# A change to a kernel

A Trainium2 kernel in raw Bass for eight cores. Each change is traced through the code before it is run; then its result is given, and at the end why.

## The inputs

From the reference program:

~~~python
D_MODEL = 1024
BATCH = 1
SEQ = 1024
DEPTH = 1
HEAD_DIM = 64
N_Q_HEADS = 8
N_KV_HEADS = 2
Q_PER_KV = N_Q_HEADS // N_KV_HEADS
ATTN_WIDTH = N_Q_HEADS * HEAD_DIM
KV_WIDTH = N_KV_HEADS * HEAD_DIM
WINDOW = 128
BLOCK = 128
ROPE_THETA = 500000.0
ROT_DIM = HEAD_DIM // 4
POOL_WINDOWS = (2, 4, 8, 16)
N_POOL_GROUPS = len(POOL_WINDOWS)
POOL_WIDTH = D_MODEL - ATTN_WIDTH
POOL_GROUP_WIDTH = POOL_WIDTH // N_POOL_GROUPS
MIX_WIDTH = ATTN_WIDTH + POOL_WIDTH
IN_PROJ_WIDTH = ATTN_WIDTH + 2 * KV_WIDTH + POOL_WIDTH
D_FF = 2816
FFN_RESIDUAL_WEIGHT = 0.5
LN_EPS = 1e-5
DEEPNORM_ALPHA = (2.0 * DEPTH) ** 0.25
DEEPNORM_BETA = (8.0 * DEPTH) ** -0.25
N_SUBLAYERS = 3
ADA_WIDTH = 3 * N_SUBLAYERS * D_MODEL
NEG_INF = -1e30
kernel_name = "hymba_swa_sink_multiscale_pool_macaron_deepnorm_adaln"
_drawn_inputs = setup_inputs
def setup_inputs(seed: int = 0) -> dict:
    key = jax.random.key(seed)
    ks = jax.random.split(key, 24)
    L, D = DEPTH, D_MODEL
    def nrm(k, shape, scale):
        return jax.random.normal(k, shape, jnp.float32) * scale
    v_cols = jnp.ones((IN_PROJ_WIDTH,), jnp.float32).at[
        ATTN_WIDTH + KV_WIDTH:ATTN_WIDTH + 2 * KV_WIDTH].set(DEEPNORM_BETA)
    return {
        "x": nrm(ks[0], (BATCH, SEQ, D), 1.0),
        "c": nrm(ks[1], (BATCH, D), 1.0),
        "w_ada": nrm(ks[2], (L, D, ADA_WIDTH), 0.1 * D ** -0.5),
        "b_ada": nrm(ks[3], (L, ADA_WIDTH), 0.01),
        "ffn1_w1": nrm(ks[4], (L, D, D_FF), D ** -0.5),
        "ffn1_w3": nrm(ks[5], (L, D, D_FF), D ** -0.5),
        "ffn1_w2": nrm(ks[6], (L, D_FF, D), DEEPNORM_BETA * D_FF ** -0.5),
        "ln1_g": 1.0 + nrm(ks[7], (L, D), 0.05),
        "ln1_b": nrm(ks[8], (L, D), 0.05),
        "w_in": nrm(ks[9], (L, D, IN_PROJ_WIDTH), D ** -0.5) * v_cols,
        "b_in": nrm(ks[10], (L, IN_PROJ_WIDTH), 0.01),
        "attn_sinks": nrm(ks[11], (L, N_Q_HEADS), 0.5),
        "w_pool": nrm(ks[12], (L, N_POOL_GROUPS, POOL_GROUP_WIDTH, POOL_GROUP_WIDTH), POOL_GROUP_WIDTH ** -0.5),
        "pool_scale": 1.0 + nrm(ks[13], (L, POOL_WIDTH), 0.1),
        "w_out": nrm(ks[14], (L, MIX_WIDTH, D), DEEPNORM_BETA * MIX_WIDTH ** -0.5),
        "b_out": nrm(ks[15], (L, D), 0.01),
        "ln2_g": 1.0 + nrm(ks[16], (L, D), 0.05),
        "ln2_b": nrm(ks[17], (L, D), 0.05),
        "ffn2_w1": nrm(ks[18], (L, D, D_FF), D ** -0.5),
        "ffn2_w3": nrm(ks[19], (L, D, D_FF), D ** -0.5),
        "ffn2_w2": nrm(ks[20], (L, D_FF, D), DEEPNORM_BETA * D_FF ** -0.5),
        "ln3_g": 1.0 + nrm(ks[21], (L, D), 0.05),
        "ln3_b": nrm(ks[22], (L, D), 0.05),
    }
def setup_inputs(seed=0):
    import zlib
    import numpy as np
    out = dict(_drawn_inputs(seed))
    spreads = {}
    factors = {'b_ada': 8.0, 'b_in': 21.408, 'attn_sinks': 30.059, 'b_out': 7.036}
    for name, (base, spread) in spreads.items():
        noise = np.random.default_rng([zlib.crc32(name.encode()), seed]).standard_normal(out[name].shape)
        drawn = base * np.exp(spread * noise) if base else spread * noise
        out[name] = __import__('jax').numpy.asarray(drawn.astype(out[name].dtype))
    for name, factor in factors.items():
        out[name] = (out[name] * factor).astype(out[name].dtype)
    return out
~~~

## The kernel

This version passes the check below. Parts that the changes do not touch are left out, as marked.

~~~python
import concourse.bass as bass
from concourse import mybir
from contextlib import ExitStack
NCORES = 8
P = 128
D = 1024
S = 1024
KC = D // P
H = 512
FF = 2816
BLOCKS = FF // (2 * P)
HEAD = 64
NH = 8
PER_KV = 4
IN_W = 1280
WIN = (2, 4, 8, 16)
ALPHA = 2.0 ** 0.25
EPS = 1e-5
PREV, OWN = 0, 1
ZA, ZB, ZC = BLOCKS, BLOCKS + 1, BLOCKS + 2
G0 = BLOCKS + 3
PANELS = G0 + BLOCKS
Z_COLS = {ZA: (0, 512), ZB: (512, 512), ZC: (1024, 256)}
Z_K, Z_V, Z_Q = 0, 128, 512
Z_POOL = (256, 384, 1024, 1152)
Z_PREV_W = 768
GATINGS = [(b, tile) for b in range(BLOCKS - 2) for tile in (PREV, OWN)]
GATINGS += [(b, tile) for tile in (PREV, OWN) for b in (BLOCKS - 2, BLOCKS - 1)]
E2 = len(GATINGS)
FIRST = 2
FRONT = 2 * FIRST
BUSY = range(FIRST, BLOCKS - 2)
GROUPS = H // P
EARLY = 4
SH1, SC1, GT1, SH2, SC2, GT2, SH3, SC3, GT3 = range(9)
LAST_W2 = (2 * BLOCKS - 2, 2 * BLOCKS - 1)
LATE = (GT1, SH2, SC2, GT2, SH3, SC3, GT3)
GATES = (GT1, GT2, GT3)
PIECES = EARLY + 2 * len(LATE)
def unit_half(a):
    return LATE[(a - EARLY) // 2], (a - EARLY) % 2
def pieces_of(unit):
    return EARLY + 2 * (LATE.index(unit) + 1)
TAKE = {
    ("A", 2, 0): 4, ("A", 3, 1): 2, ("A", 4, 1): 2, ("A", 4, 2): 4, ("A", 5, 0): 1, ("A", 5, 1): 2, ("A", 5, 2): 2, ("A", 6, 0): 3, ("A", 6, 2): 3,
    ("A", 7, 1): 2, ("A", 8, 0): 3, ("A", 8, 1): 1, ("A", 8, 2): 3, ("T", 0): 5, ("T", 1): 2, ("T", 4): 1, ("B", 0): 2, ("B", 1): 3,
    ("B", 2): 3, ("C", 2, 0): 1, ("C", 2, 1): 1, ("C", 3, 1): 1, ("C", 4, 0): 1, ("C", 9, 0): 2, ("C", 9, 1): 2,
}
PLACES = [("A", b, n) for b in BUSY for n in range(3)] + [("T", n) for n in range(5)] + [("B", n) for n in range(7)]
PLACES += [("C", b, n) for b in range(BLOCKS) for n in range(2)] + [("E", 0)]
def taken(place):
    before = sum(TAKE.get(p, 0) for p in PLACES[:PLACES.index(place)])
    return [(EARLY + n // GROUPS, n % GROUPS) for n in range(before, before + TAKE.get(place, 0))]
def completed(place):
    at = PLACES.index(place)
    return [a for a, g in taken(PLACES[at - 1]) if g == GROUPS - 1] if at > 0 else []
SPREAD_AT = {11: (0, 0), 12: (0, 1)}
LOADS = (
    "d0 w2 d1 w3 a4 d2 w4 w5 d3 a5 w6 d4 a6 a7 d5 a8 a9 d6 w7 w8 d7 w9 a10 d8 w10 a11 d9 a12 "
    "a13 d10 z0 z1 z2 o0 a14 o1 a15 g0 g1 g2 g3 d11 g4 d12 g5 g6 d13 a16 d14 g7 d15 g8 d16 g9 d17 d18 "
    "g10 d19 l0 a17"
)
KINDS = {"a": ("ada", 0), "w": ("w", 0), "z": ("w", ZA), "g": ("w", G0), "d": ("w2", 0), "o": ("wo", 0), "l": ("last", 0)}
def stream():
    order = [("ada", 0), ("ada", 1), ("w", 0), ("ada", 2), ("ada", 3), ("w", 1)]
    for load in LOADS.split():
        kind, base = KINDS[load[0]]
        order.append((kind, base + int(load[1:])))
    return order
RAW, HIGH = 6, 2
ORDER = stream()
STREAM = [what for what in ORDER if what[0] != "w2"]
PLACE = {what: n for n, what in enumerate(STREAM)}
QUARTERED = (PLACE["ada", EARLY - 1],)
def given_back(what):
    kind, x = what
    if kind == "wo":
        return E2 + 5
    if kind == "last":
        return E2 + 6 + BLOCKS
    if kind == "w":
        return GATINGS.index((x, 1)) if x < BLOCKS else E2 + 1 + x - ZA if x < G0 else E2 + 6 + x - G0
    if x < EARLY:
        return -1
    where = next(p for p in PLACES if (x, GROUPS - 1) in taken(p))
    return {"A": 2 * where[1], "T": E2 - 4 + where[1], "B": E2 + 1 + where[1] / 2, "C": E2 + 6 + where[1], "E": PANELS}[where[0]]
def assign():
    slots, holds, before = [], [None] * RAW, []
    for n, what in enumerate(STREAM):
        s = n if n < RAW else min(range(RAW), key=lambda s: (given_back(STREAM[holds[s]]), holds[s]))
        slots.append(s)
        before.append(holds[s])
        holds[s] = n
    return slots, before, min(holds, key=lambda n: given_back(STREAM[n]))
SLOT, BEFORE, LAST_FREE = assign()
USE = [SLOT[:n].count(SLOT[n]) + 1 for n in range(len(STREAM))]
V_BADA, V_G1, V_B1, V_G2, V_B2, V_BOUT, V_PS = 0, 72, 80, 88, 96, 104, 112
NV = 116
T_ID, T_OWN, T_OWN_T, T_PREV_T, T_ROPE, T_FLAG, T_NEG = 0, 128, 256, 384, 512, 576, 577
NT = 578
U1, U2P, U2O, U3 = 0, 8, 12, 16
def above(eng, sem, n):
    if n > 0:
        eng.wait_ge(sem, n)
def layer(nc, t, o_out):
    f32, f32r, u32 = mybir.dt.float32, mybir.dt.float32r, mybir.dt.uint32
    ALU, ACT, AX = mybir.AluOpType, mybir.ActivationFunctionType, mybir.AxisListType
    cur = [(nc.sbuf_base + 31) // 32 * 32]
    def at(name, shape, dtype, offset=None):
        size = 4
        for x in shape[1:]:
            size *= x
        if offset is None:
            offset = cur[0]
            cur[0] += (size + 31) // 32 * 32
        return nc.alloc_sbuf_tensor_at(name, shape, dtype, offset=offset)
    raw_at = cur[0]
    raw = [at(f"raw{s}", [P, KC, H], f32) for s in range(RAW)]
    piece = [at(f"piece{s}", [P, GROUPS, D], f32, raw_at + s * KC * H * 4) for s in range(RAW)]
    low = [at(f"low{s}", [P, KC, H], f32r, raw_at + s * KC * H * 4) for s in range(RAW)]
    last_low = at("last_low", [P, GROUPS, D], f32r, raw_at + SLOT[PLACE["last", 0]] * KC * H * 4)
    high = [at(f"high{s}", [P, KC, H], f32r) for s in range(HIGH)]
    mixed = at("mixed", [P, KC, P], f32, cur[0])
    u_hi = at("u_hi", [P, 2, KC, P], f32r)
    u_lo = at("u_lo", [P, 2, KC, P], f32r)
    h = [at(f"h{i}", [P, D], f32) for i in range(2)]
    tmp = at("tmp", [P, D], f32)
    turned = tmp.rearrange("p (k n) -> p k n", n=P)
    gate = at("gate", [P, D], f32)
    c_row = at("c_row", [P, D], f32)
    c_one = tmp[0:1, :]
    g3_row, b3_row = (piece[SLOT[LAST_FREE]][0:1, i] for i in range(2))
    gated = at("gated", [P, 2, 2 * P], f32)
    gt_hi = [at(f"gt_hi{i}", [P, 2, P], f32r) for i in range(2)]
    gt_lo = [at(f"gt_lo{i}", [P, 2, P], f32r) for i in range(2)]
    tables = at("tables", [P, NT], f32)
    vec = at("vec", [P, NV], f32)
    ones = at("ones", [P, P], f32)
    mods = at("mods", [P, 9 * KC], f32)
    coef = at("coef", [P, 3, 2, KC], f32)
    keep = at("keep", [P, 2, 2, KC], f32)
    sinks = at("sinks", [P, 2 * NH], f32)
    stats = at("stats", [P, 18], f32)
    small = at("small", [P, 8 + 2 * 28 + KC], f32)
    warm = small[:, 5:6]
    mean_var, var_eps, half_pow, rstd = small[:, 0:2], small[:, 2:3], small[:, 3:4], small[:, 4:5]
    row_max, neg_max, sink_sh, sink_exp, row_sum, denom, recip = (
        [small[:, 8 + 28 * kv + 4 * i:12 + 28 * kv + 4 * i] for kv in range(2)] for i in range(7))
    neg_sinks = sinks[:, NH:]
    over = cur[0]
    w2_raw = [at(f"w2_raw{s}", [P, 2, D], f32) for s in range(2)]
    w2_lo = [at(f"w2_lo{s}", [P, 2, D], f32r, over + s * 2 * D * 4) for s in range(2)]
    w2_hi = [at(f"w2_hi{s}", [P, 2, D], f32r) for s in range(2)]
    end = cur[0]
    cur[0] = over
    z_own = at("z_own", [P, IN_W], f32)
    z_prev = at("z_prev", [P, Z_PREV_W], f32)
# ... lines 158 to 165 left out
    own_part = probs.rearrange("p t c n -> p (t c n)")
    cur[0] = max(cur[0], end)
    assert cur[0] <= nc.sbuf_usable_end, (cur[0], nc.sbuf_usable_end)
    ident = tables[:, T_ID:T_ID + P]
    z = (z_prev, z_own)
    ctx = ExitStack()
    with ctx:
        ps = ctx.enter_context(nc.psum_tensor("ps", [P, 8, H], f32))
        def sem(name):
            return ctx.enter_context(nc.semaphore(name))
# ... lines 176 to 179 left out
        high_ok, low_ok = sem("high_ok"), sem("low_ok")
        w2h_ok, w2l_ok = sem("w2h_ok"), sem("w2l_ok")
        ada_sum, mod_ok, coef_ok = sem("ada_sum"), sem("mod_ok"), sem("coef_ok")
        spread_done, gate_ok = sem("spread_done"), sem("gate_ok")
        x_t, u32_ok, uh_ok, u_ready = sem("x_t"), sem("u32_ok"), sem("uh_ok"), sem("u_ready")
        up_done, silu_ok, g_ok, t_done, gh_ok, gl_ok, down_done = (sem(n) for n in (
            "up_done", "silu_ok", "g_ok", "t_done", "gh_ok", "gl_ok", "down_done"))
        part_done, gated_sum, ln_in, ln_stat, ln_mv, ln_var, ln_rstd, n_ok, nt_done = (sem(n) for n in (
            "part_done", "gated_sum", "ln_in", "ln_stat", "ln_mv", "ln_var", "ln_rstd", "n_ok", "nt_done"))
        z_done, z_ok, rope_part, rope_ok, kt_done, kt_ok, qt_done, qt_ok = (sem(n) for n in (
            "z_done", "z_ok", "rope_part", "rope_ok", "kt_done", "kt_ok", "qt_done", "qt_ok"))
        diff_done, diff_ok, pool_done, pooled_ok = (sem(n) for n in ("diff_done", "diff_ok", "pool_done", "pooled_ok"))
        sink_ok, sc_done, prev_ok, sel_ok, max_ok, neg_ok, sd_ok, exp_ok, den_ok, rec_ok, prob_ok = (sem(n) for n in (
            "sink_ok", "sc_done", "prev_ok", "sel_ok", "max_ok", "neg_ok", "sd_ok", "exp_ok", "den_ok", "rec_ok", "prob_ok"))
        pt_done, pt_ok, pv_done, attn_ok, turned_ok = (sem(n) for n in ("pt_done", "pt_ok", "pv_done", "attn_ok", "turned_ok"))
        res_t, res_ok, keep_ok = sem("res_t"), sem("res_ok"), sem("keep_ok")
        rows_done = sem("rows_done")
        last_in, centred, out_ok, stored = sem("last_in"), sem("centred"), sem("out_ok"), sem("stored")
        UP, TR = 4, 6
        def up_bank(e):
            return UP + (e if e < FRONT else e % 2)
        def tr_bank(e):
            return 2 + e if e < 2 else TR + e % 2
        def tick(w, q):
            return 4 * w + q + 1
        halves, parts = (slice(0, H), slice(H, D)), (slice(0, H), slice(H, H + 2 * P), slice(H + 2 * P, D))
        PARTS = [list(zip(cols, banks)) for cols, banks in ((halves, (0, 1)), (halves, (2, 3)), (parts, (4, 5, 1)), (parts, (2, 3, 0)))]
        PARTS_BEFORE = [sum(len(p) for p in PARTS[:l]) for l in range(5)]
        def part_of(cols, bank):
            return ps[:, bank, 0:cols.stop - cols.start]
        NORM_BANKS = ((0, 1), (6, 7), (6, 7), (6, 7))
        RES_BANKS = {1: (6, 7), 2: (0, 1)}
        def w2_raw_of(v):
            return piece[SLOT[PLACE["last", 0]]][:, 2 * LAST_W2.index(v):2 * LAST_W2.index(v) + 2] if v in LAST_W2 else w2_raw[v % 2]
        def w2_lo_of(v):
            return last_low[:, 2 * LAST_W2.index(v):2 * LAST_W2.index(v) + 2] if v in LAST_W2 else w2_lo[v % 2]
        def step(e):
            if e < E2:
                return 0, GATINGS[e][0], GATINGS[e][1], GATINGS[e][0]
            return 1, e - E2, OWN, G0 + e - E2
        def panel_used(w):
            if w < BLOCKS:
                return up_done, GATINGS.index((w, OWN)) + 1
            if w < G0:
                return z_done, {ZA: 3, ZB: 4, ZC: 5}[w]
            return up_done, E2 + w - G0 + 1
        def down_through(e):
            if e < E2 and GATINGS[e][0] == BLOCKS - 1:
                return part_done, PARTS_BEFORE[GATINGS[e][1] + 1]
            return down_done, e + 1 - sum(b == BLOCKS - 1 for b, _ in GATINGS[:e])
        def w2_used(v):
            return down_through(GATINGS.index((v, OWN)) if v < BLOCKS else E2 + v - BLOCKS)
        def used(n):
            kind, x = STREAM[n]
            return {"w": panel_used(x), "wo": (part_done, PARTS_BEFORE[2] + 1 + 2 * x), "ada": (ada_sum, GROUPS * (x + 1))}[kind]
        def landed(eng, n, q):
            if n in QUARTERED:
                eng.wait_ge(raw_in[SLOT[n]][q], 16 * USE[n])
            else:
                eng.wait_ge(raw_in[SLOT[n]][0], 16 * USE[n])
        def width(w):
            return Z_COLS[w][1] if w in Z_COLS else H
        def low_part(eng, w, q0, q1):
            s = SLOT[PLACE["w", w]]
            for q in range(q0, q1):
                eng.wait_ge(high_ok, tick(w, q))
                k, n = slice(2 * q, 2 * q + 2), width(w)
                eng.tensor_tensor(low[s][:, k, 0:n], raw[s][:, k, 0:n], high[w % HIGH][:, k, 0:n].bitcast(f32),
                                  ALU.subtract).then_inc(low_ok, 1)
        block = ctx.enter_context(nc.Block())
        @block.sync
        def _(sp):
            def load(n):
                kind, x = STREAM[n]
                if BEFORE[n] is not None:
                    sp.wait_ge(*used(BEFORE[n]))
                dst = raw[SLOT[n]]
                if kind == "last":
                    for v in LAST_W2:
                        sp.dma_start(w2_raw_of(v), t["down"][1, v - BLOCKS]).then_inc(last_w2_in, 16)
                    return
                if kind == "ada":
                    dst, src = piece[SLOT[n]], t["ada"][x]
                elif kind == "wo":
# ... lines 264 to 271 left out
                if n in QUARTERED:
                    for q in range(GROUPS):
                        rows = src.shape[1] // GROUPS
                        part = slice(q * rows, (q + 1) * rows)
                        sp.dma_start(dst[:, part], src[:, part]).then_inc(raw_in[SLOT[n]][q], 16)
                else:
                    sp.dma_start(dst[:, :, :], src).then_inc(raw_in[SLOT[n]][0], 16)
            def load_w2(v):
                if v == BLOCKS:
                    sp.wait_ge(pv_done, 2)
                elif v >= 2 and v != BLOCKS + 1:
                    sp.wait_ge(*w2_used(v - 2))
                sp.dma_start(w2_raw[v % 2][:, :, :], t["down"][v // BLOCKS, v % BLOCKS]).then_inc(w2_in[v % 2], 16)
# ... lines 285 to 295 left out
            for half, cols in enumerate(halves):
                sp.wait_ge(out_ok, half + 1)
                sp.dma_start(o_out[:, cols], h[1][:, cols]).then_inc(stored, 16)
            sp.wait_ge(stored, 32)
        @block.gpsimd
        def _(pool):
            pool.memset(ones[:, :], 1.0).then_inc(ones_ok, 1)
            pool.memset(half_pow, -0.5).then_inc(ones_ok, 1)
            def rows(dst, name, landed):
                pool.dma_start(dst, t[name].broadcast_to([P, t[name].shape[1]])).then_inc(landed, 16)
            pool.wait_ge(ada_sum, EARLY * GROUPS)
            rows(sinks[:, 0:NH], "sinks", sinks_in)
            def power(l):
                pool.wait_ge(ln_var, l + 1)
                pool.tensor_tensor(rstd, var_eps, half_pow, ALU.pow).then_inc(ln_rstd, 1)
# ... lines 311 to 322 left out
        def _(pe):
            def panel_product(out, w, tile, k0, k1, base=None, per=2, first=False, last=KC - 1):
                hs, ls, n = w % HIGH, SLOT[PLACE["w", w]], width(w)
                for k in range(k0, k1):
                    if k % 2 == 0 and first:
                        pe.wait_ge(low_ok, tick(w, k // 2))
                    if base is not None and k % per == 0:
                        pe.wait_ge(u_ready, base + k // per + 1)
                    x_h, x_l = u_hi[:, tile, k], u_lo[:, tile, k]
                    pe.matmul(out, x_h, high[hs][:, k, 0:n], start=(k == 0), stop=False)
                    pe.matmul(out, x_h, low[ls][:, k, 0:n], start=False, stop=False)
                    mm = pe.matmul(out, x_l, high[hs][:, k, 0:n], start=False, stop=(k == last))
                return mm
            def bank(e):
                return ps[:, up_bank(e)]
            def up(e, k0=0, k1=KC, base=None):
                f, i, tile, w = step(e)
                if k0 == 0:
                    pe.wait_ge(g_ok, e - 3 if e < FRONT + 2 else e - 1)
                mm = panel_product(bank(e), w, tile, k0, k1, base, first=tile == PREV or f == 1)
                if k1 == KC:
                    mm.then_inc(up_done, 1)
                    return mm
            def gated_transposes(e):
                pe.wait_ge(g_ok, e + 1)
                if e >= 2:
                    pe.wait_ge(gl_ok, e - 1)
                if e in SPREAD_AT:
                    pe.wait_ge(gate_ok, 2 * SPREAD_AT[e][0] + SPREAD_AT[e][1] + 1)
                for j in range(2):
                    mm = pe.transpose(ps[:, tr_bank(e), j * P:(j + 1) * P], gated[:, e % 2, j * P:(j + 1) * P], ident)
                mm.then_inc(t_done, 1)
            def down(e):
                f, i, tile, w = step(e)
                v = BLOCKS * f + i
                s, last = v % 2, i == BLOCKS - 1
                pe.wait_ge(gl_ok, e + 1)
                pe.wait_ge(w2l_ok, 2 * v + 2)
                for cols, at_bank in PARTS[tile if f == 0 else 3]:
                    out = part_of(cols, at_bank)
                    for j in range(2):
                        pe.matmul(out, gt_hi[e % 2][:, j], w2_hi[s][:, j, cols], start=(i == 0 and j == 0), stop=False)
                        pe.matmul(out, gt_hi[e % 2][:, j], w2_lo_of(v)[:, j, cols], start=False, stop=False)
                        mm = pe.matmul(out, gt_lo[e % 2][:, j], w2_hi[s][:, j, cols], start=False, stop=(last and j == 1))
                    if last:
                        mm.then_inc(part_done, 1)
                if not last:
                    mm.then_inc(down_done, 1)
            def spread(g, half, out):
                unit = GATES[g]
                pe.wait_ge(mod_ok, 2 * (pieces_of(unit) - 1 + half))
                for c in range(KC // 2):
                    k = unit * KC + KC // 2 * half + c
                    mm = pe.transpose(ps[:, out, c * P:(c + 1) * P], mods[:, k:k + 1].broadcast_to([P, P]), ident)
                mm.then_inc(spread_done, 1)
            def norm_transposes(l, tile):
                for k in range(KC):
                    if k % 4 == 0:
                        pe.wait_ge(n_ok, 2 * l + k // 4 + 1)
                    mm = pe.transpose(ps[:, NORM_BANKS[l][k // 4], k % 4 * P:(k % 4 + 1) * P], h[tile][:, k * P:(k + 1) * P], ident)
                    if k % 4 == 3:
                        mm.then_inc(nt_done, 1)
            def residual_transposes(l):
                for half in range(2):
                    pe.wait_ge(turned_ok, 8 * (l - 1) + 4 * half + 4)
                    for c in range(4):
                        mm = pe.transpose(ps[:, RES_BANKS[l][half], c * P:(c + 1) * P], turned[:, 4 * half + c], ident)
                    mm.then_inc(res_t, 1)
            def stay_busy(out, n):
                for _ in range(n):
                    pe.matmul(ps[:, out], ident, tables[:, 0:H], start=True, stop=True)
            pe.wait_ge(ones_ok, 2)
            pe.wait_ge(c_in, 16)
# ... lines 396 to 443 left out
            def project(w, tile, out, k0=0, k1=KC, base=None):
                mm = panel_product(ps[:, out, 0:width(w)], w, tile, k0, k1, base, first=tile == PREV or w in (ZB, ZC))
                if k1 == KC:
                    mm.then_inc(z_done, 1)
# ... lines 448 to 455 left out
            norm_transposes(1, OWN)
            project(ZA, PREV, 4, 6, KC, U2P)
            project(ZA, OWN, 0, base=U2O)
            project(ZB, OWN, 1, 0, 4)
            pe.wait_ge(rope_ok, 2)
            for tile in range(2):
                mm = pe.transpose(ps[:, 2, tile * P:(tile + 1) * P], z[tile][:, Z_K:Z_K + P], ident)
            mm.then_inc(kt_done, 1)
            project(ZB, OWN, 1, 4, KC)
            pe.wait_ge(z_ok, 1)
            project(ZC, OWN, 4)
            pe.wait_ge(kt_ok, 1)
            stay_busy(2, 2)
            pe.wait_ge(rope_ok, 3)
            for c in range(PER_KV):
                mm = pe.transpose(ps[:, 3, c * P:(c + 1) * P], z_own[:, Z_Q + c * P:Z_Q + (c + 1) * P], ident)
            mm.then_inc(qt_done, 1)
            def out_product(part, ks, first, last):
                cols, out = part[0], part_of(*part)
                j = cols.start // H
                n = PLACE["wo", j]
                landed(pe, n, 0)
                for k in ks:
                    mm = pe.matmul(out, mixed[:, k], raw[SLOT[n]][:, k, cols.start - j * H:cols.stop - j * H],
                                   start=(first and k == ks[0]), stop=(last and k == ks[-1]))
                return mm
            def scores(kv):
                rows = slice(kv * HEAD, (kv + 1) * HEAD)
                above(pe, sel_ok, kv)
                for c in range(PER_KV):
                    mm = pe.matmul(ps[:, c // 2, c % 2 * 2 * P:(c % 2 + 1) * 2 * P], q_t[rows, c],
                                   k_t[rows].rearrange("p t n -> p (t n)"), start=True, stop=True)
                mm.then_inc(sc_done, 1)
            def prob_transposes(kv):
                pe.wait_ge(prob_ok, kv + 1)
                for c in range(PER_KV):
                    mm = pe.transpose(ps[:, TR + kv, c * P:(c + 1) * P], probs[:, kv, c], ident)
                mm.then_inc(pt_done, 1)
            def values(kv):
                rows = slice(kv * HEAD, (kv + 1) * HEAD)
                pe.wait_ge(pt_ok, 2 * kv + 2)
                for tile in (OWN, PREV):
                    v = z[tile][:, Z_V + kv * HEAD:Z_V + (kv + 1) * HEAD]
                    mm = pe.matmul(ps[rows, 2], v, pt[:, tile].rearrange("p c n -> p (c n)"), start=(tile == OWN), stop=(tile == PREV))
                mm.then_inc(pv_done, 1)
            def pool_group(tile, g):
                c0 = Z_POOL[g] - (IN_W - Z_PREV_W if tile == PREV and g >= 2 else 0)
                return z[tile][:, c0:c0 + P]
            pe.wait_ge(qt_ok, 1)
# ... lines 505 to 509 left out
                for tile in range(2):
                    mm = pe.matmul(ps[:, 2, g * P:(g + 1) * P], pool_group(tile, g), window[:, tile, g],
                                   start=(tile == 0), stop=(tile == 1))
            mm.then_inc(diff_done, 1)
            scores(1)
            pe.wait_ge(diff_ok, 1)
            for g in range(4):
                mm = pe.matmul(ps[:, 3, g * P:(g + 1) * P], w_pool[:, g], diff_t[:, g], start=True, stop=True)
            mm.then_inc(pool_done, 1)
            pe.wait_ge(res_ok, 2)
            prob_transposes(0)
            pe.wait_ge(pooled_ok, 4)
            out_product(PARTS[2][0], (4, 5, 6, 7), True, False)
            values(0)
            prob_transposes(1)
            spread(1, 0, 3)
            pe.wait_ge(sel_ok, 2)
            spread(1, 1, 0)
            values(1)
            for part in PARTS[2][1:]:
                out_product(part, (4, 5, 6, 7), True, False)
            pe.wait_ge(attn_ok, 2)
            for part in PARTS[2]:
                out_product(part, (0, 1, 2, 3), False, True).then_inc(part_done, 1)
            stay_busy(2, 2)
            norm_transposes(2, OWN)
            stay_busy(2, 1)
            for e in range(E2, E2 + BLOCKS):
                i = e - E2
                up(e, 0, 4, U3 if i == 0 else None)
                if i > 0:
                    gated_transposes(e - 1)
                up(e, 4, KC, U3 if i == 0 else None)
                if i == 0:
                    residual_transposes(2)
                else:
                    pe.wait_ge(res_ok, 4)
                    down(e - 1)
# ... lines 548 to 551 left out
            pe.wait_ge(last_in, 32)
            pe.wait_ge(gate_ok, 6)
            for row, first_bank in ((g3_row, UP), (b3_row, TR)):
                for half, cols in enumerate(halves):
                    mm = pe.matmul(ps[:, first_bank + half], ones[0:1, :], row[:, cols], start=True, stop=True)
                mm.then_inc(rows_done, 1)
        @block.scalar
        def _(act):
            def high_part(w, q0, q1):
                n, width_w = PLACE["w", w], width(w)
                if w >= HIGH and q0 == 0:
                    act.wait_ge(*panel_used(w - HIGH))
                for q in range(q0, q1):
                    landed(act, n, q)
                    k = slice(2 * q, 2 * q + 2)
                    act.activation(high[w % HIGH][:, k, 0:width_w], raw[SLOT[n]][:, k, 0:width_w], ACT.Copy).then_inc(high_ok, 1)
            def w2_high(v, j):
                if j == 0:
                    if v in LAST_W2:
                        act.wait_ge(last_w2_in, 32)
                    else:
                        act.wait_ge(w2_in[v % 2], 16 * (v // 2 + 1))
                    if v >= 2:
                        act.wait_ge(*w2_used(v - 2))
                act.activation(w2_hi[v % 2][:, j], w2_raw_of(v)[:, j], ACT.Copy).then_inc(w2h_ok, 1)
            def silu(e):
                act.wait_ge(up_done, e + 1)
                if e >= 2:
                    act.wait_ge(t_done, e - 1)
                act.activation(gated[:, e % 2], ps[:, up_bank(e), 0:2 * P], ACT.Silu).then_inc(silu_ok, 1)
            def gated_high(e):
                act.wait_ge(t_done, e + 1)
                if e >= 2:
                    act.wait_ge(*down_through(e - 2))
                src = ps[:, tr_bank(e), 0:2 * P].rearrange("p (j n) -> p j n", j=2)
                act.activation(gt_hi[e % 2][:, :, :], src, ACT.Copy).then_inc(gh_ok, 1)
            def modulate(l):
                sub = 1 + l // 2
                act.wait_ge(coef_ok, 3 * sub)
                if l == 1:
                    act.wait_ge(z_done, 1)
                for k in range(KC):
                    if k % 4 == 0:
                        act.wait_ge(nt_done, 2 * l + k // 4 + 1)
                    act.activation(tmp[:, k * P:(k + 1) * P], ps[:, NORM_BANKS[l][k // 4], k % 4 * P:(k % 4 + 1) * P], ACT.Identity,
                                   bias=coef[:, sub, 1, k:k + 1], scale=coef[:, sub, 0, k:k + 1]).then_inc(u32_ok, 1)
            def residual(l):
                act.wait_ge(keep_ok, 5)
                act.wait_ge(u_ready, (U2O, U3)[l - 1] + KC // 2)
                for k in range(KC):
                    act.activation(turned[:, k], ps[:, NORM_BANKS[l][k // 4], k % 4 * P:(k % 4 + 1) * P], ACT.Identity,
                                   bias=keep[:, l - 1, 1, k:k + 1], scale=keep[:, l - 1, 0, k:k + 1]).then_inc(turned_ok, 1)
            def residual_store(l):
                for half in range(2):
                    act.wait_ge(res_t, 2 * (l - 1) + half + 1)
                    act.activation(h[0][:, half * H:(half + 1) * H], ps[:, RES_BANKS[l][half]], ACT.Copy).then_inc(res_ok, 1)
            def gate_store(g, half, bank):
                act.wait_ge(spread_done, 2 * g + half + 1)
                if g > 0:
                    act.wait_ge(gated_sum, PARTS_BEFORE[g + 1])
                act.activation(gate[:, half * H:(half + 1) * H], ps[:, bank], ACT.Copy,
                               scale=1.0 if GATES[g] == GT2 else 0.5).then_inc(gate_ok, 1)
            def spread_gate(e):
                if e in SPREAD_AT:
                    gate_store(*SPREAD_AT[e], TR + e % 2)
            def load_table(func):
                act.wait_ge(ones_ok, 2)
                act.activation(warm, ones[:, 0:1], func).then_inc(warm_ok, 1)
# ... lines 620 to 682 left out
            act.wait_ge(kt_done, 1)
            act.activation(k_t[:, :, :], ps[:, 2, 0:2 * P].rearrange("p (t n) -> p t n", t=2), ACT.Copy).then_inc(kt_ok, 1)
            act.wait_ge(qt_done, 1)
            act.activation(q_t[:, :, :], ps[:, 3].rearrange("p (c n) -> p c n", c=PER_KV), ACT.Copy).then_inc(qt_ok, 1)
            def pooled():
                act.wait_ge(pool_done, 1)
                for g in range(4):
                    act.activation(mixed[:, 4 + g], ps[:, 3, g * P:(g + 1) * P], ACT.Copy, scale=vec[:, V_PS + g:V_PS + g + 1]).then_inc(pooled_ok, 1)
            def prev_scores(kv):
                act.wait_ge(sc_done, kv + 1)
                src = ps[:, 0:2].rearrange("p b (c k) -> p (b c) k", c=2)[:, :, 0:P]
                act.activation(probs[:, kv], src, ACT.Identity, bias=tables[:, T_NEG:T_NEG + 1],
                               scale=tables[:, T_FLAG:T_FLAG + 1]).then_inc(prev_ok, 1)
            def exps(kv):
                act.wait_ge(neg_ok, kv + 1)
                for c in range(PER_KV):
                    act.activation(probs[:, kv, c], probs[:, kv, c], ACT.Exp, bias=neg_max[kv][:, c:c + 1], scale=HEAD ** -0.5,
                                   accum_out=row_sum[kv][:, c:c + 1]).then_inc(exp_ok, 1)
                act.wait_ge(sd_ok, kv + 1)
                act.activation(sink_exp[kv], sink_sh[kv], ACT.Exp).then_inc(exp_ok, 1)
            def attended(kv):
                rows = slice(kv * HEAD, (kv + 1) * HEAD)
                act.wait_ge(pv_done, kv + 1)
                act.activation(mixed[rows, 0:PER_KV], ps[rows, 2].rearrange("p (c n) -> p c n", c=PER_KV), ACT.Copy).then_inc(attn_ok, 1)
            prev_scores(0)
            residual_store(1)
            act.wait_ge(diff_done, 1)
            act.activation(diff_t[:, :, :], ps[:, 2].rearrange("p (g n) -> p g n", g=4), ACT.Copy).then_inc(diff_ok, 1)
            exps(0)
            prev_scores(1)
# ... lines 713 to 715 left out
            attended(0)
            gate_store(1, 0, 3)
            gate_store(1, 1, 0)
            high_part(G0, 0, 1)
            attended(1)
            high_part(G0, 1, 4)
            high_part(G0 + 1, 0, 4)
            modulate(2)
            residual(2)
            for e in range(E2, E2 + BLOCKS):
                i = e - E2
                silu(e)
                for j in range(2):
                    w2_high(BLOCKS + i, j)
                if i + 2 < BLOCKS:
                    high_part(G0 + i + 2, 0, 2)
                if i == 0:
                    residual_store(2)
                gated_high(e)
                if i + 2 < BLOCKS:
                    high_part(G0 + i + 2, 2, 4)
            for half in range(2):
                gate_store(2, half, (1, UP + 1)[half])
        @block.vector
        def _(dve):
            def w2_low(v, j0, j1):
                for j in range(j0, j1):
                    dve.wait_ge(w2h_ok, 2 * v + j + 1)
                    dve.tensor_tensor(w2_lo_of(v)[:, j], w2_raw_of(v)[:, j], w2_hi[v % 2][:, j].bitcast(f32), ALU.subtract).then_inc(w2l_ok, 1)
            def gate_product(e):
                dve.wait_ge(silu_ok, e + 1)
                dve.tensor_tensor(gated[:, e % 2], gated[:, e % 2], ps[:, up_bank(e), 2 * P:4 * P], ALU.mult).then_inc(g_ok, 1)
            def gated_low(e):
                dve.wait_ge(gh_ok, e + 1)
                src = ps[:, tr_bank(e), 0:2 * P].rearrange("p (j n) -> p j n", j=2)
                dve.tensor_tensor(gt_lo[e % 2][:, :, :], src, gt_hi[e % 2][:, :, :].bitcast(f32), ALU.subtract).then_inc(gl_ok, 1)
            def ada(a, g0=0, g1=GROUPS):
                n = PLACE["ada", a]
                for g in range(g0, g1):
                    if a < EARLY:
                        out = coef[:, 0, g // 2, 2 * a + g % 2:2 * a + g % 2 + 1]
                    else:
                        k = unit_half(a)[0] * KC + GROUPS * unit_half(a)[1] + g
                        out = mods[:, k:k + 1]
                    landed(dve, n, g)
                    row = piece[SLOT[n]][:, g]
                    dve.scalar_tensor_tensor(row, row, 1.0, c_row[:, :], ALU.mult, ALU.mult, accum_out=out).then_inc(ada_sum, 1)
            def ada_store(a):
                dve.wait_ge(ada_sum, GROUPS * (a + 1))
                if a < EARLY:
                    for x, (unit, plus) in enumerate(((SC1, 1.0), (SH1, 0.0))):
# ... lines 767 to 775 left out
            def coefs(s):
                a, b = coef[:, s, 0], coef[:, s, 1]
                sh, sc = (mods[:, u * KC:(u + 1) * KC] for u in ((SH2, SC2), (SH3, SC3))[s - 1])
                g, beta = (vec[:, v:v + KC] for v in ((V_G1, V_B1), (V_G2, V_B2))[s - 1])
                dve.wait_ge(mod_ok, 2 * pieces_of((SC2, SC3)[s - 1]))
                dve.scalar_tensor_tensor(a, sc, 1.0, g, ALU.add, ALU.mult).then_inc(coef_ok, 1)
                dve.scalar_tensor_tensor(b, sc, 1.0, beta, ALU.add, ALU.mult).then_inc(coef_ok, 1)
                dve.wait_ge(coef_ok, 3 * s - 1)
                dve.tensor_tensor(b, b, sh, ALU.add).then_inc(coef_ok, 1)
            def keep_coefs(l):
                g, beta = (vec[:, v:v + KC] for v in ((V_G1, V_B1), (V_G2, V_B2))[l - 1])
                dve.tensor_scalar(keep[:, l - 1, 0], g, ALPHA, None, ALU.mult).then_inc(keep_ok, 1)
                if l == 2:
                    dve.tensor_scalar(keep[:, 1, 1], beta, ALPHA, None, ALU.mult).then_inc(keep_ok, 1)
                    return
                bias = small[:, 64:64 + KC]
                dve.wait_ge(mod_ok, 2 * pieces_of(GT2))
                dve.tensor_tensor(bias, mods[:, GT2 * KC:(GT2 + 1) * KC], vec[:, V_BOUT:V_BOUT + KC], ALU.mult).then_inc(keep_ok, 1)
                dve.wait_ge(keep_ok, 4)
                dve.scalar_tensor_tensor(keep[:, 0, 1], beta, ALPHA, bias, ALU.mult, ALU.add).then_inc(keep_ok, 1)
            def first_input(k):
                u = tmp[:, k % 4 * 2 * P:(k % 4 + 1) * 2 * P].rearrange("p (t n) -> p t n", t=2)
                dve.wait_ge(u32_ok, k + 1)
                dve.wait_ge(uh_ok, k + 1)
                dve.tensor_tensor(u_lo[:, :, k], u, u_hi[:, :, k].bitcast(f32), ALU.subtract).then_inc(u_ready, 1)
            def input_parts(l, tile):
                for pair in range(KC // 2):
                    u = tmp[:, 2 * pair * P:(2 * pair + 2) * P].rearrange("p (k n) -> p k n", k=2)
                    x_h, x_l = u_hi[:, tile, 2 * pair:2 * pair + 2], u_lo[:, tile, 2 * pair:2 * pair + 2]
                    dve.wait_ge(u32_ok, KC * (l + 1) + 2 * pair + 2)
                    dve.tensor_copy(x_h, u).then_inc(uh_ok, 1)
                    dve.wait_ge(uh_ok, KC + KC // 2 * l + pair + 1)
                    dve.tensor_tensor(x_l, u, x_h.bitcast(f32), ALU.subtract).then_inc(u_ready, 1)
            def norm_stats(l):
                x, scratch = h[0] if l == 0 else h[1], own_part if l == 1 else tmp
                dve.wait_ge(gate_ok, (2, 2, 4, 6)[l])
                dve.wait_ge(u_ready, (U2P, U2O, U3, U3 + KC // 2)[l])
                before = PARTS_BEFORE[l]
                for i, (cols, bank) in enumerate(PARTS[l]):
                    dve.wait_ge(part_done, before + i + 1)
                    dve.tensor_tensor(scratch[:, cols], part_of(cols, bank), gate[:, cols], ALU.mult).then_inc(gated_sum, 1)
                    dve.wait_ge(gated_sum, before + i + 1)
                    if l >= 2:
                        dve.wait_ge(res_ok, 2 * (l - 2) + cols.start // H + 1)
                        dve.tensor_tensor(x[:, cols], scratch[:, cols], h[0][:, cols], ALU.add).then_inc(ln_in, 1)
                    else:
                        dve.scalar_tensor_tensor(x[:, cols], x[:, cols], ALPHA, scratch[:, cols], ALU.mult, ALU.add).then_inc(ln_in, 1)
                    dve.wait_ge(ln_in, before + i + 1)
                    dve.bn_stats(stats[:, 6 * i:6 * i + 6], x[:, cols]).then_inc(ln_stat, 1)
                dve.wait_ge(ln_stat, PARTS_BEFORE[l + 1])
                dve.bn_aggr(mean_var, stats[:, 0:6 * len(PARTS[l])]).then_inc(ln_mv, 1)
                dve.wait_ge(ln_mv, l + 1)
                dve.tensor_scalar(var_eps, mean_var[:, 1:2], EPS, None, ALU.add).then_inc(ln_var, 1)
            def normalise(l):
                x = h[0] if l == 0 else h[1]
                dve.wait_ge(ln_rstd, l + 1)
                for cols in halves:
                    dve.tensor_scalar(x[:, cols], x[:, cols], mean_var[:, 0:1], rstd, ALU.subtract, ALU.mult).then_inc(n_ok, 1)
            dve.wait_ge(c_ok, 1)
            ada(0)
# ... lines 836 to 866 left out
            def more(*place):
                for a in completed(place):
                    ada_store(a)
                for a, g in taken(place):
                    ada(a, g, g + 1)
# ... lines 872 to 915 left out
            def z_store(n):
                w, tile = ((ZA, PREV), (ZA, OWN), (ZB, OWN), (ZC, PREV), (ZC, OWN))[n]
                c0, cn = Z_COLS[w]
                dve.wait_ge(z_done, (2, 3, 4, 1, 5)[n])
                if n == 0:
                    dve.wait_ge(mix_in, 48)
                to = Z_PREV_W - cn if (w, tile) == (ZC, PREV) else c0
                dve.tensor_tensor(z[tile][:, to:to + cn], ps[:, z_bank[n], 0:cn], b_in[:, c0:c0 + cn], ALU.add).then_inc(z_ok, 1)
# ... lines 924 to 949 left out
            def probabilities(kv):
                dve.wait_ge(exp_ok, 5 * (kv + 1))
                dve.tensor_tensor(denom[kv], row_sum[kv], sink_exp[kv], ALU.add).then_inc(den_ok, 1)
                dve.wait_ge(den_ok, kv + 1)
                dve.reciprocal(recip[kv], denom[kv]).then_inc(rec_ok, 1)
                dve.wait_ge(rec_ok, kv + 1)
                dve.tensor_tensor(probs[:, kv], probs[:, kv], recip[kv].unsqueeze(2).broadcast_to([P, PER_KV, P]), ALU.mult).then_inc(prob_ok, 1)
            def masked(kv):
                dve.wait_ge(pt_done, kv + 1)
                above(dve, pv_done, kv)
                for tile, m in ((OWN, T_OWN_T), (PREV, T_PREV_T)):
                    dve.tensor_tensor(pt[:, tile], ps[:, TR + kv].rearrange("p (c n) -> p c n", c=PER_KV),
                                      tables[:, m:m + P].unsqueeze(1).broadcast_to([P, PER_KV, P]), ALU.mult).then_inc(pt_ok, 1)
# ... lines 963 to 987 left out
            coefs(2)
            low_part(dve, G0, 0, 4)
            more("B", 5)
            norm_stats(2)
            normalise(2)
            low_part(dve, G0 + 1, 0, 1)
            input_parts(2, OWN)
            low_part(dve, G0 + 1, 1, 4)
            more("B", 6)
            for e in range(E2, E2 + BLOCKS):
                i = e - E2
                gate_product(e)
                w2_low(BLOCKS + i, 0, 2)
                if i + 2 < BLOCKS:
                    low_part(dve, G0 + i + 2, 0, 2)
                more("C", i, 0)
                gated_low(e)
                if i + 2 < BLOCKS:
                    low_part(dve, G0 + i + 2, 2, 4)
                more("C", i, 1)
            more("E", 0)
            norm_stats(3)
            for half, cols in enumerate(halves):
                x = h[1][:, cols]
                if half == 0:
                    dve.wait_ge(rows_done, 1)
                dve.scalar_tensor_tensor(x, x, mean_var[:, 0:1], ps[:, UP + half], ALU.subtract, ALU.mult).then_inc(centred, 1)
                if half == 0:
                    dve.wait_ge(ln_rstd, 4)
                    dve.wait_ge(rows_done, 2)
                dve.wait_ge(centred, half + 1)
                dve.scalar_tensor_tensor(x, x, rstd, ps[:, TR + half], ALU.mult, ALU.add).then_inc(out_ok, 1)
def _tables(core):
# ... lines 1021 to 1027 left out
    tables[:, T_FLAG] = core > 0
    tables[:, T_NEG] = 0.0 if core else -1e30
    rot = HEAD // 4
    freq = (500000.0 ** (-np.arange(0, rot, 2, dtype=np.float64) / rot)).astype(np.float32)
# ... lines 1032 to 1041 left out
def _chunks(a):
    return a.reshape(a.shape[0] // P, P, a.shape[1]).swapaxes(0, 1)
def kernel(**inputs):
# ... lines 1045 to 1054 left out
    def columns(*names):
        return [_chunks(v[n].reshape(-1, 1))[:, :, 0] for n in names]
    ada = v["w_ada"].T.reshape(9, KC, P, D)
# ... lines 1058 to 1061 left out
        w1, w3 = (v[f + n].reshape(D, BLOCKS, 2 * P) for n in ("_w1", "_w3"))
# ... lines 1063 to 1078 left out
    for core in range(NCORES):
# ... lines 1080 to 1083 left out
    t = {name: nc.dram_tensor(name, a.shape, mybir.dt.from_np(a.dtype), kind="ExternalInput").ap() for name, a in in_maps[0].items()}
    out = nc.dram_tensor("out", (P, D), mybir.dt.float32, kind="ExternalOutput").ap()
# ... lines 1086 to 1089 left out
~~~

## The check

Each version is built for the chip and then run in the instruction-level simulator with its race detector on. The run must end, and the outputs must be finite and agree with the reference within bounds. A version can fail by a data race, a semaphore race, a deadlock, NaN or inf, wrong values, a read of memory that it has not written, or a refusal by the build. The simulator fills memory that was never written with NaN and refuses most reads of bytes that still belong to an earlier tile.

## Change 1, to the kernel above

~~~diff
--- before.py
+++ after.py
@@ -119,7 +119,9 @@
     piece = [at(f"piece{s}", [P, GROUPS, D], f32, raw_at + s * KC * H * 4) for s in range(RAW)]
     low = [at(f"low{s}", [P, KC, H], f32r, raw_at + s * KC * H * 4) for s in range(RAW)]
     last_low = at("last_low", [P, GROUPS, D], f32r, raw_at + SLOT[PLACE["last", 0]] * KC * H * 4)
+    high_at = cur[0]
     high = [at(f"high{s}", [P, KC, H], f32r) for s in range(HIGH)]
+    last_high = at("last_high", [P, GROUPS, D], f32r, high_at + (PANELS - 2) % HIGH * KC * H * 4)
     mixed = at("mixed", [P, KC, P], f32, cur[0])
     u_hi = at("u_hi", [P, 2, KC, P], f32r)
     u_lo = at("u_lo", [P, 2, KC, P], f32r)
@@ -140,7 +142,7 @@
     coef = at("coef", [P, 3, 2, KC], f32)
     keep = at("keep", [P, 2, 2, KC], f32)
     sinks = at("sinks", [P, 2 * NH], f32)
-    stats = at("stats", [P, 18], f32)
+    stats = at("stats", [P, 24], f32)
     small = at("small", [P, 8 + 2 * 28 + KC], f32)
     warm = small[:, 5:6]
     mean_var, var_eps, half_pow, rstd = small[:, 0:2], small[:, 2:3], small[:, 3:4], small[:, 4:5]
@@ -202,8 +204,9 @@
             return 2 + e if e < 2 else TR + e % 2
         def tick(w, q):
             return 4 * w + q + 1
-        halves, parts = (slice(0, H), slice(H, D)), (slice(0, H), slice(H, H + 2 * P), slice(H + 2 * P, D))
-        PARTS = [list(zip(cols, banks)) for cols, banks in ((halves, (0, 1)), (halves, (2, 3)), (parts, (4, 5, 1)), (parts, (2, 3, 0)))]
+        halves, quarters = [[slice(n * D // m, (n + 1) * D // m) for n in range(m)] for m in (2, 4)]
+        parts = (*quarters[:2], halves[1])
+        PARTS = [list(zip(cols, banks)) for cols, banks in ((halves, (0, 1)), (halves, (2, 3)), (quarters, (4, 5, 1, 0)), (parts, (2, 3, 0)))]
         PARTS_BEFORE = [sum(len(p) for p in PARTS[:l]) for l in range(5)]
         def part_of(cols, bank):
             return ps[:, bank, 0:cols.stop - cols.start]
@@ -211,6 +214,8 @@
         RES_BANKS = {1: (6, 7), 2: (0, 1)}
         def w2_raw_of(v):
             return piece[SLOT[PLACE["last", 0]]][:, 2 * LAST_W2.index(v):2 * LAST_W2.index(v) + 2] if v in LAST_W2 else w2_raw[v % 2]
+        def w2_hi_of(v):
+            return last_high[:, 2 * LAST_W2.index(v):2 * LAST_W2.index(v) + 2] if v in LAST_W2 else w2_hi[v % 2]
         def w2_lo_of(v):
             return last_low[:, 2 * LAST_W2.index(v):2 * LAST_W2.index(v) + 2] if v in LAST_W2 else w2_lo[v % 2]
         def step(e):
@@ -231,7 +236,7 @@
             return down_through(GATINGS.index((v, OWN)) if v < BLOCKS else E2 + v - BLOCKS)
         def used(n):
             kind, x = STREAM[n]
-            return {"w": panel_used(x), "wo": (part_done, PARTS_BEFORE[2] + 1 + 2 * x), "ada": (ada_sum, GROUPS * (x + 1))}[kind]
+            return {"w": panel_used(x), "wo": (part_done, PARTS_BEFORE[2] + 2 + 2 * x), "ada": (ada_sum, GROUPS * (x + 1))}[kind]
         def landed(eng, n, q):
             if n in QUARTERED:
                 eng.wait_ge(raw_in[SLOT[n]][q], 16 * USE[n])
@@ -361,9 +366,9 @@
                 for cols, at_bank in PARTS[tile if f == 0 else 3]:
                     out = part_of(cols, at_bank)
                     for j in range(2):
-                        pe.matmul(out, gt_hi[e % 2][:, j], w2_hi[s][:, j, cols], start=(i == 0 and j == 0), stop=False)
+                        pe.matmul(out, gt_hi[e % 2][:, j], w2_hi_of(v)[:, j, cols], start=(i == 0 and j == 0), stop=False)
                         pe.matmul(out, gt_hi[e % 2][:, j], w2_lo_of(v)[:, j, cols], start=False, stop=False)
-                        mm = pe.matmul(out, gt_lo[e % 2][:, j], w2_hi[s][:, j, cols], start=False, stop=(last and j == 1))
+                        mm = pe.matmul(out, gt_lo[e % 2][:, j], w2_hi_of(v)[:, j, cols], start=False, stop=(last and j == 1))
                     if last:
                         mm.then_inc(part_done, 1)
                 if not last:
@@ -465,7 +470,6 @@
             pe.wait_ge(z_ok, 1)
             project(ZC, OWN, 4)
             pe.wait_ge(kt_ok, 1)
-            stay_busy(2, 2)
             pe.wait_ge(rope_ok, 3)
             for c in range(PER_KV):
                 mm = pe.transpose(ps[:, 3, c * P:(c + 1) * P], z_own[:, Z_Q + c * P:Z_Q + (c + 1) * P], ident)
@@ -519,14 +523,15 @@
             pe.wait_ge(res_ok, 2)
             prob_transposes(0)
             pe.wait_ge(pooled_ok, 4)
-            out_product(PARTS[2][0], (4, 5, 6, 7), True, False)
+            for part in PARTS[2][:2]:
+                out_product(part, (4, 5, 6, 7), True, False)
             values(0)
             prob_transposes(1)
             spread(1, 0, 3)
             pe.wait_ge(sel_ok, 2)
             spread(1, 1, 0)
             values(1)
-            for part in PARTS[2][1:]:
+            for part in PARTS[2][2:]:
                 out_product(part, (4, 5, 6, 7), True, False)
             pe.wait_ge(attn_ok, 2)
             for part in PARTS[2]:
@@ -571,9 +576,11 @@
                         act.wait_ge(last_w2_in, 32)
                     else:
                         act.wait_ge(w2_in[v % 2], 16 * (v // 2 + 1))
-                    if v >= 2:
+                    if v in LAST_W2:
+                        act.wait_ge(*panel_used(PANELS - 2))
+                    elif v >= 2:
                         act.wait_ge(*w2_used(v - 2))
-                act.activation(w2_hi[v % 2][:, j], w2_raw_of(v)[:, j], ACT.Copy).then_inc(w2h_ok, 1)
+                act.activation(w2_hi_of(v)[:, j], w2_raw_of(v)[:, j], ACT.Copy).then_inc(w2h_ok, 1)
             def silu(e):
                 act.wait_ge(up_done, e + 1)
                 if e >= 2:
@@ -725,8 +732,9 @@
             for e in range(E2, E2 + BLOCKS):
                 i = e - E2
                 silu(e)
-                for j in range(2):
-                    w2_high(BLOCKS + i, j)
+                if i + 1 < BLOCKS:
+                    for j in range(2):
+                        w2_high(BLOCKS + i, j)
                 if i + 2 < BLOCKS:
                     high_part(G0 + i + 2, 0, 2)
                 if i == 0:
@@ -734,6 +742,9 @@
                 gated_high(e)
                 if i + 2 < BLOCKS:
                     high_part(G0 + i + 2, 2, 4)
+                elif i + 2 == BLOCKS:
+                    for j in range(2):
+                        w2_high(BLOCKS + i + 1, j)
             for half in range(2):
                 gate_store(2, half, (1, UP + 1)[half])
         @block.vector
@@ -741,7 +752,7 @@
             def w2_low(v, j0, j1):
                 for j in range(j0, j1):
                     dve.wait_ge(w2h_ok, 2 * v + j + 1)
-                    dve.tensor_tensor(w2_lo_of(v)[:, j], w2_raw_of(v)[:, j], w2_hi[v % 2][:, j].bitcast(f32), ALU.subtract).then_inc(w2l_ok, 1)
+                    dve.tensor_tensor(w2_lo_of(v)[:, j], w2_raw_of(v)[:, j], w2_hi_of(v)[:, j].bitcast(f32), ALU.subtract).then_inc(w2l_ok, 1)
             def gate_product(e):
                 dve.wait_ge(silu_ok, e + 1)
                 dve.tensor_tensor(gated[:, e % 2], gated[:, e % 2], ps[:, up_bank(e), 2 * P:4 * P], ALU.mult).then_inc(g_ok, 1)
@@ -997,13 +1008,16 @@
             for e in range(E2, E2 + BLOCKS):
                 i = e - E2
                 gate_product(e)
-                w2_low(BLOCKS + i, 0, 2)
+                if i + 1 < BLOCKS:
+                    w2_low(BLOCKS + i, 0, 2)
                 if i + 2 < BLOCKS:
                     low_part(dve, G0 + i + 2, 0, 2)
                 more("C", i, 0)
                 gated_low(e)
                 if i + 2 < BLOCKS:
                     low_part(dve, G0 + i + 2, 2, 4)
+                elif i + 2 == BLOCKS:
+                    w2_low(BLOCKS + i + 1, 0, 2)
                 more("C", i, 1)
             more("E", 0)
             norm_stats(3)
~~~

### Trace

1. The hunks, in order.
- SBUF: `last_high` is laid over `high[(PANELS - 2) % HIGH]`.
- `stats` grows from 18 to 24 columns.
- `PARTS[2]` becomes four quarters in banks (4, 5, 1, 0). `PARTS[3]` becomes widths 256, 256, 512 in banks (2, 3, 0).
- `w2_hi_of` is new.
- The `used` count for "wo" goes from +1 to +2.
- `down` reads `w2_hi_of(v)`.
- One `stay_busy(2, 2)` is removed.
- PE makes two early pool products before `values(0)`, and the other two after `values(1)`.
- `w2_high` waits on `panel_used(PANELS - 2)` for the last two blocks.
- ACT and DVE prepare v=21 in trip i=9, not i=10.

2. Constants. BLOCKS = 11, ZA = 11, G0 = 14, PANELS = 25, E2 = 9*2+4 = 22, LAST_W2 = (20, 21). Panel 23 has 23 % 2 = 1, so `last_high` covers `high[1]`. Its size is 4*1024*4 = 16384 bytes, equal to KC*H*4 = 16384. v=20 takes rows 0:2 and v=21 takes rows 2:4. `stats` was 72 bytes, padded to 96, and is now exactly 96. SBUF does not grow.

3. Is `high[1]` free when ACT writes `last_high`? `panel_used(23)` gives up_done >= 22+23-14+1 = 32, which is the last matmul of up(31), i=9. Those matmuls are the last PE readers of `high[1]`. up(31) itself waited on low_ok for all of panel 23, so DVE's reads of `high[1]` are done too, and so are ACT's writes, which low_part waited for through high_ok. Panel 24 sits in `high[0]`. The wait `act.wait_ge(*panel_used(PANELS - 2))` closes it.

4. Counts of w2h_ok and w2l_ok. ACT at i=0 does v=11 and at i=8 does v=19. At i=9 it does v=20 (ticks 41, 42), then v=21 after `gated_high(31)` (43, 44). At i=10 it does none. DVE matches: w2_low(20) comes before `gated_low(31)` and w2_low(21) after it. down(31) waits w2l_ok 42 and down(32) waits 44. Every block appears exactly once.

5. Can the new order at i=9 deadlock? `gated_high(31)` needs t_done 32, from PE's gated_transposes(31) after up(32, 0, 4). That needs low_ok for panel 24, made in trip i=8, and g_ok 31. None of it needs v=21. The load of "last" keeps its wait, and ACT waits for last_w2_in 32 on both. No cycle shows here.

6. Who writes `last_high` before it is read? ACT's Copy writes it in f32r. DVE reads it as f32 after w2h_ok, and PE reads it after w2l_ok. The in-place `last_low` subtraction on v=21 follows the ACT read through w2h_ok 43 and 44. Nothing here is unwritten.

7. Part counts. Lengths are 2, 2, 4, 3, so PARTS_BEFORE = [0, 2, 4, 8, 11]. wo 0 is used by quarters 0 and 1, finished at part_done 6 = 4+2+0. wo 1 is finished at 8 = 4+2+2. In `out_product`, `cols.start // H` gives 0, 0, 1, 1 and the slices stay within 512. norm_stats(2) waits part_done 5 to 8 and fills stats 0:24. norm_stats(3) waits 9 to 11, and `gate_store(2)` waits gated_sum 8. All agree.

8. PARTS[3] in banks 2, 3 and 0 with a 512-wide part in bank 0. 512 fp32 is one full bank, which is legal. residual_transposes(2) writes bank 0 before down(22), and `pe.wait_ge(res_ok, 4)` covers ACT's read of it. That place holds.

9. The removed `stay_busy(2, 2)` wrote bank 2 only and carried no increment. The wait on kt_ok in front of it stays, so no count changes.

10. Quarter 1 now goes into bank 5 before `values(0)`. Banks 4 and 5 belonged to the first FFN's up products, and bank 4 to projections. The part of the code where ZC PREV is projected and `z_bank` is set is left out. Printed `pooled_ok` 4 depends on diff_done, whose operands include the z pool columns, so the projections needed for it have been stored. No fault is visible there.

11. Quarter 3 now goes into bank 0. What else lives in bank 0 at that time? PE's order is:
- `prob_transposes(1)`
- `spread(1, 0, 3)`
- `pe.wait_ge(sel_ok, 2)`
- `spread(1, 1, 0)`, which writes gate columns to bank 0 and raises spread_done to 4
- `values(1)`
- `for part in PARTS[2][2:]`, giving bank 1, then bank 0 with start=True
- `pe.wait_ge(attn_ok, 2)`

ACT's reader is `gate_store(1, 1, 0)`: it waits spread_done 4 and gated_sum 4, then copies `ps[:, 0]` into `gate[:, 512:1024]` and increments gate_ok to 4. Formerly PARTS[2] used banks 4, 5 and 1, so this round put no product into bank 0.

12. Does anything make PE wait for that ACT read? Between `spread(1, 1, 0)` and the first matmul into bank 0, PE waits only for pt_ok 4 in `values(1)` and for the landing of wo 1.
- pt_ok comes from DVE's `masked(1)`, which waits pt_done 2 and pv_done 1. Both are PE increments made without gate_ok.
- The load of wo 1 waits for ada_sum 56, which DVE raises before it waits for gate_ok 4.
- The sel_ok 2 wait stands before the spread, so it orders the score reads but not this one.
- attn_ok 2 would order it, because ACT runs `gate_store(1, 1, 0)` before `attended(1)`. However, it comes after the start=True products of the pool half.
- DVE's printed wait for gate_ok 4 is in norm_stats(2), which also needs part_done 5, later on PE. Some DVE lines around `masked(1)` are left out; nothing printed there ties `masked(1)` to gate_ok.

13. What does the overlap mean? PE can write bank 0 while ACT is still reading the spread gate, or before it reads it at all. The Trainium skill's PSUM page states that a TensorE write and a ScalarE read on one bank and quadrant at once is a collision, and that access must be guarded by a semaphore per bank. Both accesses cover all 128 partitions. Columns 0:256 are also the same bytes: they hold the gate for output columns 512:768. Program order on PE does not order ACT, since the skill's overview has engines synchronising only through semaphores.

14. Is the later use of bank 0 sound? norm_stats(2) reads it after part_done 8, and residual_transposes(2) writes it only after turned_ok, which follows u_ready 20, itself after norm_stats(2). That closes, leaving only step 12's pair open.

15. Weighing. The `last_high` overlay, the counts and the space all close. The unordered pair is `spread(1, 1, 0)` with ACT's read of bank 0 against PE's `out_product` for the fourth quarter in bank 0. It is unordered on every schedule, so a race detector should report it; wrong gate values would be only its consequence on some timings. The forecast is a data race in PSUM bank 0, with small doubt left for the omitted DVE lines.

Verdict before the run: it fails with a data race (chance of passing: 7 in 100).

### Result

The version failed with a data race.

~~~text
PsumBankConflict: PSUM bank conflict (core 0): PE WRITE(ps) and the earlier Activation READ(ps) both use PSUM bank 0, partitions 0-31, and nothing orders them: the earlier instruction is Activation instruction #192 and engine PE is only synchronized with Activation instructions through #188.
Prior Instruction I-2625 : ACT Activation wait:S[gated_sum]>=4 out=[dt.float32@gate_77_set+512:[[1024, 128], [1, 512]]] in=[dt.float32@ps_set:[[4096, 128], [1, 512]], 0, 1, 0] func=ActivationFunctionType.Copy  update:S[gate_ok]++1
Current Instruction I-1557 :  PE Matmult wait:S[raw_in5_0]>=96 out=[dt.float32@ps_set:[[4096, 128], [1, 256]]] in=[dt.float32@raw5_54_set+2304:[[4096, 128], [1, 256]], dt.float32@mixed_71_set+512:[[1024, 128], [1, 128]]] start_tensor_calc=True stop_tensor_calc=False tile_size=(128, 128) tile_position=(0, 0) 
~~~

## Trying a fix

Steps 11 and 12 found this. Prior I-2625 is `gate_store(1, 1, 0)` reading bank 0; current I-1557 is the fourth quarter's k=4 product (`raw5` +2304, 256 columns). PE knows Activation only through #188, not #192. PE needs a wait for `gate_ok` 4 before that product.

~~~diff
--- before.py
+++ after.py
@@ -532,4 +532,5 @@
             spread(1, 1, 0)
             values(1)
+            pe.wait_ge(gate_ok, 4)
             for part in PARTS[2][2:]:
                 out_product(part, (4, 5, 6, 7), True, False)
~~~

`gate_ok` reaches 4 only when the bank 0 copy completes, so the start product must follow it. That copy needs `spread_done` 4 and `gated_sum` 4, both earlier on PE's path, and it precedes `attended(1)`, so no cycle shows. No count or space changes. The remaining risk is a fault hidden behind this one, in the bank 5 quarter, `PARTS[3]` or `last_high`, where some related lines are left out. Chance of passing: 88 in 100.

The patched version passed the check.

The run confirms that the race is gone and that no second fault lay behind it in the simulator; the patched version was not run on a chip. The patch cures the fault. Standing before the loop, the wait also holds back the bank 1 quarter, which could overlap the copy if the wait stood just before the bank 0 quarter. The forecast's "both earlier on PE's path" is inexact: DVE raises `gated_sum`, and PE's `n_ok` wait follows it.

## Why change 1 failed

The deciding rule is that two engines on one bank and quadrant need a semaphore between them; it is in the Trainium skill's PSUM page and in the message. Before the change `PARTS[2]` used banks 4, 5 and 1, so bank 0 was next written by `residual_transposes(2)`, after `turned_ok`.

A chip is exposed too: the product can overwrite the gate columns or raise PSUM_COLLISION, depending on timing (not run).

The trace in hindsight. Steps 11 and 12 decided it, and they hold: they named the pair and showed that `attn_ok` 2 comes too late.

Step 10 rested on left-out lines (`z_bank`, ZC PREV), and step 12 partly on left-out DVE lines around `masked(1)`. The message settles the step 12 doubt: nothing hidden ordered PE behind the read. The patched version keeps the `last_high` overlay and the bank 5 quarter as they were, which supports steps 3 to 6 and 10 in the simulator.

To carry over. When a change gives an accumulation a further PSUM bank, list the last read or write of that bank by each other engine and find what orders it before the accumulation's first write there, since a wait standing later in the same sequence, like `attn_ok` here, does not cover it.
